# A change to a kernel

A Trainium2 kernel in Tile for eight cores. Each change is traced through the code before it is run; then its result is given, and at the end why.

## The inputs

From the reference program:

~~~python
D_MODEL = 1024
BATCH = 1
SEQ = 256
DEPTH = 1
HG_HEADS = 4
HG_DK = 128
HG_DV = 128
HG_KEY_WIDTH = HG_HEADS * HG_DK
HG_WIDTH = HG_HEADS * HG_DV
HG_CHUNK = 64
MB_HEADS = 8
MB_DH = 64
MB_WIDTH = MB_HEADS * MB_DH
MB_BLOCK = 256
MB_TOPK = 3
MB_QCHUNK = 16
REL_BUCKETS = 32
REL_MAX_DIST = 128
N_GROUPS = 4
EXPERTS_PER_GROUP = 8
N_EXPERTS = N_GROUPS * EXPERTS_PER_GROUP
TOP_K = 2
EXPERT_HIDDEN = 512
MOE_BLOCK = 128
DN_ALPHA = (2.0 * DEPTH) ** 0.25
DN_BETA = (8.0 * DEPTH) ** -0.25
NORM_EPS = 1e-5
IN_SIZES = (HG_KEY_WIDTH, HG_KEY_WIDTH, HG_WIDTH, HG_WIDTH, MB_WIDTH, MB_WIDTH, MB_WIDTH, D_MODEL, D_MODEL)
IN_COLS = sum(IN_SIZES)
kernel_name = 'hybrid_hgrn2_moba_hmoe_block'
_drawn_inputs = setup_float32
def setup_float32(seed: int = 0) -> dict:
    key = jax.random.key(0)
    ks = jax.random.split(key, 20)
    f32 = jnp.float32
    L = DEPTH
    def normal(k, shape, std):
        return jax.random.normal(k, shape, f32) * std
    col_scale = jnp.concatenate([jnp.full((n,), s, f32) for n, s in
                                 zip(IN_SIZES, (1.0, 1.0, DN_BETA, 1.0, 1.0, 1.0, DN_BETA, 1.0, 1.0))])
    return {
        'x': normal(ks[0], (BATCH, SEQ, D_MODEL), 1.0),
        'w_in': normal(ks[1], (L, D_MODEL, IN_COLS), D_MODEL ** -0.5) * col_scale,
        'b_in': normal(ks[2], (L, IN_COLS), 0.02),
        'lb_logits': normal(ks[3], (L + 1, HG_KEY_WIDTH), 0.5),
        'hg_norm_g': 1.0 + normal(ks[4], (L, HG_WIDTH), 0.1),
        'rel_bias': normal(ks[5], (REL_BUCKETS, MB_HEADS), 0.5),
        'w_proj_a': normal(ks[6], (L, HG_WIDTH, D_MODEL), DN_BETA * HG_WIDTH ** -0.5),
        'w_proj_b': normal(ks[7], (L, MB_WIDTH, D_MODEL), DN_BETA * MB_WIDTH ** -0.5),
        'w_out': normal(ks[8], (L, D_MODEL, D_MODEL), DN_BETA * D_MODEL ** -0.5),
        'ln1_g': 1.0 + normal(ks[9], (L, D_MODEL), 0.1),
        'ln1_b': normal(ks[10], (L, D_MODEL), 0.02),
        'w_group': normal(ks[11], (L, D_MODEL, N_GROUPS), D_MODEL ** -0.5),
        'b_group': normal(ks[12], (L, N_GROUPS), 0.01),
        'w_expert': normal(ks[13], (L, D_MODEL, N_EXPERTS), D_MODEL ** -0.5),
        'b_expert': normal(ks[14], (L, N_EXPERTS), 0.01),
        'w_gate_up': normal(ks[15], (L, N_EXPERTS, D_MODEL, 2 * EXPERT_HIDDEN), D_MODEL ** -0.5),
        'w_down': normal(ks[16], (L, N_EXPERTS, EXPERT_HIDDEN, D_MODEL), DN_BETA * EXPERT_HIDDEN ** -0.5),
        'ln2_g': 1.0 + normal(ks[17], (L, D_MODEL), 0.1),
        'ln2_b': normal(ks[18], (L, D_MODEL), 0.02),
    }
def setup_float32(seed=0):
    import zlib
    import numpy as np
    out = dict(_drawn_inputs(seed))
    spreads = {}
    factors = {'b_in': 4.448,
     'lb_logits': 6.653,
     'hg_norm_g': 3.82,
     'rel_bias': 4.593,
     'b_group': 15.424,
     'b_expert': 22.48,
     'ln2_b': 2.925}
    for name, (base, spread) in spreads.items():
        noise = np.random.default_rng([zlib.crc32(name.encode()), seed]).standard_normal(out[name].shape)
        drawn = base * np.exp(spread * noise) if base else spread * noise
        out[name] = __import__('jax').numpy.asarray(drawn.astype(out[name].dtype))
    for name, factor in factors.items():
        out[name] = (out[name] * factor).astype(out[name].dtype)
    return out
def setup_inputs():
    return {k: jnp.asarray(v).astype(jnp.bfloat16) for k, v in setup_float32(0).items()}
~~~

## The kernel

This version passes the check below.

~~~python
import contextlib
import math
import ml_dtypes
import numpy as np
import concourse.bass as bass
from concourse import mybir
BF = mybir.dt.bfloat16
F32 = mybir.dt.float32
ALU = mybir.AluOpType
ACTF = mybir.ActivationFunctionType
AX = mybir.AxisListType
ALPHA = 2.0 ** 0.25
EPS = 1e-5
LEVELS = (64, 32, 16, 8, 4, 2, 1)
CAP = 64
DEPTH = 4
N0, N1, N2, N3 = 6, 7, 4, 3
N4 = 48 - N0 - N1 - N2 - N3
GROUPS = [list(range(8))]
def input_shard_spec():
    A = ("core_a", "core_b", "hbm")
    return {
        "w_gate_up": (None, A, None, None),
        "w_down": (None, A, None, None),
        "w_out": (None, A, None),
        "w_proj_a": (None, None, A),
        "w_proj_b": (None, None, A),
    }
def _bucket(d):
    if d < 16:
        return d
    v = np.float32(np.log(np.float32(d) / np.float32(16))) / np.float32(math.log(128 / 16)) * np.float32(16)
    return min(16 + int(np.float32(v)), 31)
def _tables():
    cols, off = [], {}
    def put(name, arr):
        off[name] = sum(c.shape[1] for c in cols)
        cols.append(arr.reshape(128, -1).astype(np.float32))
    mk = np.zeros((32, 6, 32))
    for l, h in enumerate(LEVELS[2:]):
        for s in range(32):
            for t in range(32):
                if s // (2 * h) == t // (2 * h) and s % (2 * h) < h <= t % (2 * h):
                    mk[s, l, t] = 1
    mk[:, 5, :] = np.eye(32)
    put("mask", np.tile(mk.reshape(32, 192), (4, 1)))
    sel = np.zeros((128, 2, 2, 16))
    for r in range(128):
        for ql in range(2):
            sel[r, ql, ql, r % 16] = 1
    put("sel", sel)
    st = np.zeros((128, 128))
    for m in range(128):
        for n in range(128):
            if m // 64 == n // 64 and m % 16 == n % 16:
                st[m, n] = 1.0 / 1024
    put("seltok", st)
    oh = np.zeros((128, 384))
    for i in range(384):
        if i >= 128:
            oh[_bucket(i - 128), i] = 1
        else:
            oh[32, i] = -1e30
    put("oh", oh[:, ::-1])
    rw = np.zeros((128, 128))
    for m in range(128):
        rw[m // 16, m] = 1
    put("rows", rw)
    return np.concatenate(cols, 1).astype(ml_dtypes.bfloat16), off
def kernel(tc, ins, outs):
    nc = tc.nc
    out = outs[0]
    V, S, G, T, Q = nc.vector, nc.scalar, nc.gpsimd, nc.tensor, nc.sync
    tab, off = _tables()
    NT = tab.shape[1]
    tab_d = nc.inline_tensor(tab, name="k_tab")
    SYNC = mybir.DependencyInfo(mybir.DependencyClass.Sync, mybir.DependencyReason.DATA)
    def dep(a, b, why):
        tc.add_manual_dep(a.ins, b.ins.name, SYNC, reason=why)
    with (
        tc.tile_pool(name="w", bufs=1) as wp,
        tc.tile_pool(name="s", bufs=1) as sp,
        tc.tile_pool(name="ps", bufs=8, space=bass.MemoryType.PSUM) as pp,
        tc.tile_pool(name="dr", bufs=1, space=bass.MemoryType.DRAM) as dp,
    ):
        def sb(name, shape, dt=F32, tag=None):
            return sp.tile(shape, dt, name=name, tag=tag or name)
        def psf(name):
            return pp.tile([128, 512], F32, name=name, tag="ps")
        def psb(name):
            return pp.tile([128, 1024], BF, name=name, tag="ps")
        with contextlib.ExitStack() as ctx:
            hgA = sb("hgA", [128, 8, 128], BF)
            mbA = sb("mbA", [128, 4, 256], BF)
            p1r = sb("p1r", [128, 2, 1024], BF)
            x1n = sb("x1n", [128, 8, 256], BF)
            cA = sb("cA", [128, 2, 32])
            p2r = sb("p2r", [128, 2, 1024], BF)
            x2n = sb("x2n", [128, 8, 256], BF)
            recvs = [hgA, mbA, p1r, x1n, cA, p2r, x2n]
            ctx.enter_context(tc.manual_schedule())
            cc = ctx.enter_context(tc.collective(replica_groups=GROUPS, shared_outs=[r[:] for r in recvs], sems=10))
            se = cc.sems
            def xchg(k, dst, src, **kw):
                inc = cc.remote_dma_broadcast_einops(dst, src, remote_sem=se[k], **kw)
                cc.wait_inc(se[k], inc, acquire=[dst])
            S.preload_act_table_set("natural_log_exp_and_others")
            x = sb("x", [128, 2, 1024], BF)
            cst = sb("cst", [128, NT], BF)
            wi = wp.tile([128, 8, 960], BF, name="wi")
            bi = sb("bi", [1, 960], BF)
            ones = sb("ones", [128, 512], BF)
            xsrc = ins["x"][0].rearrange("(a p) d -> p a d", p=128)
            win = ins["w_in"][0]
            loads = []
            def paced(o, i, lag=3):
                c = Q.dma_start(out=o, in_=i)
                if len(loads) >= lag:
                    dep(c, loads[-lag], "keep the queues short")
                loads.append(c)
            def load_t(eng, name, w):
                eng.dma_start(out=cst[:, off[name] : off[name] + w], in_=tab_d[:, off[name] : off[name] + w])
            wgu = wp.tile([128, 4, 8, 1024], BF, name="wgu")
            rows = wgu[0:1, 3].rearrange("o k n -> o (k n)")
            lbr, ngr_, bir = rows[:, 0:1024], rows[:, 1024:1536], rows[:, 1536:7168]
            rbf = sb("rbf", [33, 8], BF)
            G.memset(rbf[:], 1.0)
            S.dma_start(out=x[:, 0], in_=xsrc[:, 0])
            Q.dma_start(out=lbr.rearrange("o (s n) -> o s n", s=2), in_=ins["lb_logits"][:, :].unsqueeze(0))
            S.dma_start(out=x[:, 1], in_=xsrc[:, 1])
            Q.dma_start(out=bir, in_=ins["b_in"][0:1, :])
            pq = nc.sync.partition_id()
            S.dma_start(out=rbf[0:32, :], in_=ins["rel_bias"][:, :])
            S.dma_start(out=cst[0:33, off["oh"] : off["oh"] + 512], in_=tab_d[0:33, off["oh"] : off["oh"] + 512])
            S.dma_start(out=ngr_, in_=ins["hg_norm_g"][0:1, :])
            tms = sb("tms", [128, 128])
            G.iota(tms[:], pattern=[[1, 128]], base=0, channel_multiplier=-1, allow_small_or_imprecise_dtypes=True)
            V.memset(ones[:], 1.0)
            ident = sb("ident", [128, 128], BF)
            V.tensor_scalar(ident[:], tms[:], 0.0, None, ALU.is_equal)
            ident = ident[:]
            mown = sb("mown", [128, 8, 128], BF)
            V.tensor_scalar(mown[:, 7], tms[:], 0.0, None, ALU.is_ge)
            for l, h in enumerate(LEVELS):
                c_ = mown[:, 7].rearrange("p (n w) -> p n w", w=2 * h)
                V.tensor_tensor(out=mown[:, l].rearrange("p (n w) -> p n w", w=2 * h), in0=c_, in1=c_[:, :, h - 1 : h].broadcast_to([128, 64 // h, 2 * h]), op=ALU.not_equal)
            pv = nc.vector.partition_id()
            hv = pv // 2
            mprev = sb("mprev", [128, 128], BF)
            ltri = sb("ltri", [128, 128], BF)
            V.tensor_scalar(mprev[:], tms[:], 0.0, None, ALU.is_lt)
            V.tensor_scalar(ltri[:], tms[:], 0.0, None, ALU.is_gt)
            head = pq // 2
            segs, pos = {}, 0
            for name, base, n in (
                ("i", 1024 + head * 128, 128), ("f", 512 + head * 128, 128), ("g", 1536 + head * 128, 128),
                ("q", head * 128, 128), ("v", 3072 + pq * 64, 64), ("mq", 2048 + pq * 64, 64),
                ("mk", 2560 + pq * 64, 64), ("ga", 3584 + pq * 128, 128), ("gb", 4608 + pq * 128, 128),
            ):
                segs[name] = (pos, n, base)
                pos += n
            boff = {"q": 0, "f": 128, "i": 256, "g": 384, "mq": 512, "mk": 576, "v": 640, "ga": 704, "gb": 832}
            def load_w(name):
                p0, n, base = segs[name]
                paced(wi[:, :, p0 : p0 + n], win[:, bass.ds(base, n)].rearrange("(k p) n -> p k n", p=128))
            load_w("f")
            load_w("q")
            Asb = sb("Asb", [128, 128], BF)
            G.memset(Asb[:], 0.0)
            nhalf = sb("nhalf", [128, 1])
            G.memset(nhalf[:], -0.5)
            epsr = sb("epsr", [128, 2])
            G.memset(epsr[:, 0:1], 0.0)
            G.memset(epsr[:, 1:2], EPS)
            par = sb("par", [128, 2])
            G.iota(par[:], pattern=[[1, 2]], base=0, channel_multiplier=0, allow_small_or_imprecise_dtypes=True)
            onef = sb("onef", [1, 128])
            G.memset(onef[:], 1.0)
            lnr = sb("lnr", [8, 4, 256], BF)
            for n, nm_ in enumerate(("ln1_g", "ln1_b", "ln2_g", "ln2_b")):
                ap0 = ins[nm_][0:1, :]
                G.dma_start(out=lnr[:, n, :], in_=bass.AP(ap0.tensor, ap0.offset, [[0, 2], [256, 4], [1, 256]]))
            wr = sb("wr", [128, 4, 2, 36], BF)
            wrg = sb("wrg", [128, 4, 2, 4], BF)
            wre = sb("wre", [128, 4, 2, 32], BF)
            G.dma_start(out=wrg[:].rearrange("p q h e -> p q (h e)"), in_=ins["w_group"][0].rearrange("(q p h) e -> p q (h e)", q=4, h=2))
            G.dma_start(out=wre[:].rearrange("p q h e -> p q (h e)"), in_=ins["w_expert"][0].rearrange("(q p h) e -> p q (h e)", q=4, h=2))
            br = sb("br", [1, 36], BF)
            G.dma_start(out=br[:, 0:4], in_=ins["b_group"][0:1, :])
            G.dma_start(out=br[:, 4:36], in_=ins["b_expert"][0:1, :])
            load_w("mq")
            load_w("mk")
            load_w("i")
            load_w("v")
            load_w("g")
            load_w("ga")
            load_w("gb")
            wpa = wp.tile([128, 4, 128], BF, name="wpa")
            wpb = wp.tile([128, 4, 128], BF, name="wpb")
            wo = wp.tile([128, 1024], BF, name="wo")
            paced(wpa[:], ins["w_proj_a"][0].rearrange("(h p) n -> p h n", p=128))
            paced(wpb[:], ins["w_proj_b"][0].rearrange("(p j) n -> p j n", j=4))
            paced(wo[:], ins["w_out"][0])
            wd = wp.tile([128, 4, 4, 1024], BF, name="wd")
            chunks, parts = [], []
            for e in range(4):
                gu = ins["w_gate_up"][0, e].rearrange("(k p) n -> p k n", p=128)
                dn = ins["w_down"][0, e].rearrange("(k p) n -> p k n", p=128)
                for c in range(8):
                    parts.append((wgu[:, e, c], gu[:, c]))
                for c in range(4):
                    if e < 3:
                        parts.append((wd[:, e, c], dn[:, c]))
                    else:
                        k, n_ = slice(c % 2 * 2, c % 2 * 2 + 2), slice(c // 2 * 512, c // 2 * 512 + 512)
                        parts.append((wd[:, e, k, n_], dn[:, k, n_]))
            def stream(n, after=None):
                for i in range(n):
                    o, s_ = parts[len(chunks)]
                    c = Q.dma_start(out=o, in_=s_)
                    if i == 0 and after is not None:
                        dep(c, after, "leave the queues to the exchange")
                    prev = (loads + chunks)[-DEPTH]
                    dep(c, prev, "pace the weight stream")
                    chunks.append(c)
            stream(N0)
            jf = sb("jf", [128, 1])
            def warm(n):
                pw = psf("pwm")
                for _ in range(n):
                    T.matmul(pw[:], lhsT=ones[:, 0:128], rhs=ones[:], start=True, stop=True)
            warm(4)
            xT = sb("xT", [128, 8, 256], BF)
            def x_t(a):
                for kh in range(2):
                    pt_ = psb("xtp")
                    for k in range(4):
                        kk_ = 4 * kh + k
                        T.transpose(pt_[:, k * 128 : (k + 1) * 128], x[:, a, kk_ * 128 : (kk_ + 1) * 128], ident)
                    eng = V.tensor_copy if kh == 0 else S.copy
                    eng(xT[:, 4 * kh : 4 * kh + 4, a * 128 : (a + 1) * 128], pt_[:, 0:512].rearrange("p (k t) -> p k t", k=4))
            x_t(0)
            lbd = sb("lbd1", [1, 2, 128])
            l0 = lbr[:, bass.ds(hv * 128, 128)]
            l1 = lbr[:, bass.ds(hv * 128 + 512, 128)]
            V.tensor_tensor(out=lbd[:, 0], in0=l1, in1=l0, op=ALU.subtract)
            V.tensor_tensor(out=lbd[:, 1], in0=l0, in1=l1, op=ALU.subtract)
            V.tensor_scalar(lbd[:], lbd[:], 40.0, None, ALU.min)
            rbt = sb("rbt", [33, 1], BF)
            V.tensor_copy(rbt[:], rbf[:, bass.ds(pv, 1)])
            x_t(1)
            xO = sb("xO", [128, 8, 128], BF)
            V.tensor_copy(xO[:], xT[:, :, bass.ds((pv % 2) * 128, 128)])
            for b0, r0, n_, w_, d_ in ((0, 0, 4, 128, hv * 128), (512, 2048, 3, 64, pv * 64), (704, 3584, 2, 128, pv * 128)):
                src_ = bir[:, r0 : r0 + n_ * (512 if r0 < 3584 else 1024)].rearrange("o (s n) -> o s n", s=n_)
                V.tensor_copy(bi[0:1, b0 : b0 + n_ * w_].rearrange("o (s n) -> o s n", s=n_), src_[:, :, bass.ds(d_, w_)])
            V.tensor_copy(jf[:], par[:, bass.ds(pv % 2, 1)])
            ngr = sb("ngr", [1, 128], BF)
            V.tensor_copy(ngr[:], ngr_[:, bass.ds(hv * 128, 128)])
            def proj_tok(o, lhs, name):
                p0, n, _ = segs[name]
                for k in range(8):
                    T.matmul(o, lhsT=lhs[:, k], rhs=wi[:, k, p0 : p0 + n], start=(k == 0), stop=False)
                T.matmul(o, lhsT=ones[0:1, 0:128], rhs=bi[0:1, boff[name] : boff[name] + n], start=False, stop=True)
            def proj_col(o, rhs, name, ntok):
                p0, n, _ = segs[name]
                for k in range(8):
                    T.matmul(o, lhsT=wi[:, k, p0 : p0 + n], rhs=rhs[:, k], start=(k == 0), stop=False)
                T.matmul(o, lhsT=bi[0:1, boff[name] : boff[name] + n], rhs=ones[0:1, 0:ntok], start=False, stop=True)
            x0 = xT[:, :, 0:128]
            x1_ = xT[:, :, 128:256]
            def b2(ap, n):
                return ap.unsqueeze(1).broadcast_to([ap.shape[0], n, ap.shape[1]])
            def fl(ap):
                return ap.rearrange("p a b -> p (a b)")
            BIGE = float(2.0**62)
            S.activation(lbd[:], lbd[:], ACTF.Exp)
            S.activation(lbd[:], lbd[:], ACTF.Ln, bias=1.0)
            S.activation(lbd[:], lbd[:], ACTF.Exp, scale=-1.0)
            warm(1)
            pf = psf("pf")
            proj_tok(pf[:, 128:256], x0, "f")
            proj_tok(pf[:, 0:128], xO, "f")
            ef = sb("ef", [128, 2, 128])
            S.activation(fl(ef[:]), pf[:, 0:256], ACTF.Exp, scale=-1.0)
            V.tensor_scalar(ef[:], ef[:], BIGE, None, ALU.min)
            plb = psf("plb")
            T.matmul(plb[:, 0:256], lhsT=onef[:], rhs=fl(lbd[:]), start=True, stop=True)
            lb_ = plb[:, 0:128]
            oml = sb("oml", [128, 128])
            S.copy(oml[:], plb[:, 128:256])
            ohp = psf("ohp")
            o_ = off["oh"]
            T.matmul(ohp[:, 0:384], lhsT=rbt[:].broadcast_to([33, 128]), rhs=cst[0:33, o_ : o_ + 384], start=True, stop=True)
            png = psf("png")
            T.matmul(png[:, 0:128], lhsT=ones[0:1, 0:128], rhs=ngr[:], start=True, stop=True)
            L1 = sb("L1", [128, 2, 128])
            L2 = sb("L2", [128, 2, 128])
            tl = sb("tl", [128, 2, 128])
            V.tensor_tensor(out=tl[:], in0=ef[:], in1=b2(lb_, 2), op=ALU.mult)
            S.activation(L1[:], ef[:], ACTF.Ln, bias=1.0)
            S.activation(L2[:], tl[:], ACTF.Ln, bias=1.0)
            wrow = sb("wrow", [128, 384], BF)
            V.tensor_copy(wrow[:], ohp[:, 0:384])
            load_t(G, "mask", 192 + 64 + 128)
            tb = sb("tb", [128, 256], BF)
            w0 = wrow[0:1, :]
            G.dma_start(out=tb[:], in_=bass.AP(w0.tensor, w0.offset + 127, [[384, 1], [-1, 128], [1, 256]]))
            pqt = psf("pqt")
            proj_col(pqt[:, 0:128], xO, "q", 128)
            lf = sb("lf", [128, 2, 128])
            lhi = sb("lhi", [128, 2, 128], BF)
            llo = sb("llo", [128, 2, 128], BF)
            V.tensor_tensor(out=lf[:], in0=L2[:], in1=L1[:], op=ALU.subtract)
            V.tensor_copy(lhi[:], lf[:])
            V.tensor_tensor(out=llo[:], in0=lf[:], in1=lhi[:], op=ALU.subtract)
            rf = sb("rf", [128, 2, 128])
            S.activation(rf[:], L1[:], ACTF.Exp, scale=-1.0)
            G.tensor_tensor(out=ef[:], in0=ef[:], in1=b2(oml[:], 2), op=ALU.mult)
            xs = sb("xs", [128, 256], BF)
            xr4 = ins["x"][0].rearrange("(a s p) (q f) -> s a q p f", a=2, s=8, q=4)
            pg_ = nc.gpsimd.partition_id()
            for a in range(2):
                G.dma_start(out=xs[64 * a : 64 * a + 64, :], in_=xr4[bass.ds(pg_, 1), a][0])
            seltok = sb("seltok", [128, 128])
            G.tensor_copy(seltok[:], cst[:, off["seltok"] : off["seltok"] + 128])
            G.tensor_copy(wr[:, :, :, 0:4], wrg[:])
            G.tensor_copy(wr[:, :, :, 4:36], wre[:])
            iota = sb("iota", [128, CAP])
            G.iota(iota[:], pattern=[[1, CAP]], base=-1000, channel_multiplier=0, allow_small_or_imprecise_dtypes=True)
            eq = sb("eq", [128, 128])
            S.activation(eq[:], pqt[:, 0:128], ACTF.Exp, scale=-1.0)
            V.tensor_scalar(eq[:], eq[:], BIGE, None, ALU.min)
            S.activation(eq[:], eq[:], ACTF.Ln, bias=1.0)
            S.activation(eq[:], eq[:], ACTF.Exp, scale=-1.0)
            kb = sb("kb", [128, 2, 128], BF)
            V.tensor_tensor(out=kb[:], in0=ef[:], in1=rf[:], op=ALU.mult)
            qT = sb("qT", [128, 128], BF)
            V.tensor_tensor(out=qT[:], in0=pqt[:, 0:128], in1=eq[:], op=ALU.mult)
            pm = psf("pm")
            proj_col(pm[0:64, 0:256], xT, "mq", 256)
            E = sb("E", [128, 9, 128], BF)
            QE = sb("QE", [128, 8, 128], BF)
            KE = sb("KE", [128, 7, 128], BF)
            for hlf in (1, 0):
                pe = psf("pe")
                for src, st in ((lhi, True), (llo, False)):
                    T.matmul(pe[:], lhsT=src[:, 0], rhs=fl(mown[:, 4 * hlf : 4 * hlf + 4]), start=st, stop=not st)
                S.activation(fl(E[:, 4 * hlf : 4 * hlf + 4]), pe[:], ACTF.Exp)
                if hlf:
                    pk = psb("pk")
                    for a in range(2):
                        T.transpose(pk[:, a * 128 : (a + 1) * 128], kb[:, a], ident)
                    kT = sb("kT", [128, 2, 128], BF)
                    V.tensor_copy(fl(kT[:]), pk[:, 0:256])
            pe = psf("pe")
            for src, st in ((lhi, True), (llo, False)):
                T.matmul(pe[:, 0:128], lhsT=src[:, 1], rhs=mprev[:], start=st, stop=not st)
            S.activation(E[:, 8], pe[:, 0:128], ACTF.Exp)
            proj_col(pm[0:64, 256:512], xT, "mk", 256)
            V.tensor_tensor(out=QE[:, 4:8], in0=E[:, 4:8], in1=b2(qT[:], 4), op=ALU.mult)
            V.tensor_tensor(out=KE[:, 4:7], in0=E[:, 4:7], in1=b2(kT[:, 0], 3), op=ALU.mult)
            V.tensor_tensor(out=QE[:, 0:4], in0=E[:, 0:4], in1=b2(qT[:], 4), op=ALU.mult)
            V.tensor_tensor(out=KE[:, 0:4], in0=E[:, 0:4], in1=b2(kT[:, 0], 4), op=ALU.mult)
            KP = sb("KP", [128, 128], BF)
            V.tensor_tensor(out=KP[:], in0=E[:, 8], in1=kT[:, 1], op=ALU.mult)
            mq = sb("mq", [64, 256], BF)
            mk = sb("mk", [64, 256], BF)
            S.mul(mq[:], pm[0:64, 0:256], 0.125)
            S.copy(mk[:], pm[0:64, 256:512])
            pS = psf("pS")
            for b in range(4):
                sl = slice(32 * b, 32 * b + 32)
                for l in range(6):
                    kl = KE[:, 2 + l, sl] if l < 5 else kT[:, 0, sl]
                    ql = QE[:, 2 + l, sl] if l < 5 else qT[:, sl]
                    T.matmul(pS[sl, l * 32 : l * 32 + 32], lhsT=kl, rhs=ql, start=True, stop=True, tile_position=(0, 32 * b))
            pA = psf("pA")
            T.matmul(pA[:, 0:128], lhsT=KP[:], rhs=QE[:, 7], start=True, stop=True)
            T.matmul(pA[0:64, 192:256], lhsT=KE[:, 0, 0:64], rhs=QE[:, 0, 64:128], start=True, stop=True)
            T.matmul(pA[0:32, 160:192], lhsT=KE[:, 1, 0:32], rhs=QE[:, 1, 32:64], start=True, stop=True)
            T.matmul(pA[64:96, 224:256], lhsT=KE[:, 1, 64:96], rhs=QE[:, 1, 96:128], start=True, stop=True)
            pz = psf("pz")
            T.matmul(pz[:, 0:128], lhsT=mq[:, 0:128], rhs=mk[:, 0:128], start=True, stop=False)
            T.matmul(pz[:, 0:128], lhsT=ident, rhs=tb[:, 128:256], start=False, stop=True)
            T.matmul(pz[:, 128:384], lhsT=mq[:, 128:256], rhs=mk[:], start=True, stop=False)
            T.matmul(pz[:, 128:384], lhsT=ident, rhs=tb[:], start=False, stop=True)
            pi = psf("pi")
            proj_tok(pi[:, 0:128], xO, "i")
            proj_tok(pi[:, 128:256], x0, "i")
            Sm = sb("Sm", [128, 6, 32])
            V.tensor_tensor(out=fl(Sm[:]), in0=pS[:, 0:192], in1=cst[:, off["mask"] : off["mask"] + 192], op=ALU.mult)
            AsT = sb("AsT", [128, 32], BF)
            with nc.allow_low_precision("one nonzero term per sum"):
                V.tensor_reduce(out=AsT[:], in_=Sm[:].rearrange("p a b -> p b a"), axis=AX.X, op=ALU.add)
            nm = sb("nm", [128, 2])
            V.tensor_reduce(out=nm[:, 0:1], in_=pz[:, 0:128], axis=AX.X, op=ALU.max, negate=True)
            V.tensor_reduce(out=nm[:, 1:2], in_=pz[:, 128:384], axis=AX.X, op=ALU.max, negate=True)
            APv = sb("APv", [128, 128], BF)
            S.mul(APv[:], pA[:, 0:128], jf[:])
            S.copy(Asb[0:64, 64:128], pA[0:64, 192:256])
            S.copy(Asb[0:32, 32:64], pA[0:32, 160:192])
            S.copy(Asb[64:96, 96:128], pA[64:96, 224:256])
            for b in range(4):
                sl = slice(32 * b, 32 * b + 32)
                S.copy(Asb[sl, sl], AsT[sl])
            pb = sb("pb", [128, 384], BF)
            rsum = sb("rsum", [128, 2])
            S.activation(pb[:, 0:128], pz[:, 0:128], ACTF.Exp, bias=nm[:, 0:1], accum_out=rsum[:, 0:1])
            S.activation(pb[:, 128:384], pz[:, 128:384], ACTF.Exp, bias=nm[:, 1:2], accum_out=rsum[:, 1:2])
            rr = sb("rr", [128, 2])
            V.reciprocal(rr[:], rsum[:])
            V.tensor_scalar(pb[:, 0:128], pb[:, 0:128], rr[:, 0:1], None, ALU.mult)
            V.tensor_scalar(pb[:, 128:384], pb[:, 128:384], rr[:, 1:2], None, ALU.mult)
            rs_ = sb("rs_", [128, 1])
            vi = sb("vi", [128, 2, 128], BF)
            S.copy(fl(vi[:]), pi[:, 0:256])
            pv_ = psf("pv")
            proj_tok(pv_[:, 0:64], x0, "v")
            proj_tok(pv_[:, 64:128], x1_, "v")
            pg = psf("pg")
            proj_tok(pg[:, 0:128], xO, "g")
            eg = sb("eg", [128, 128])
            S.activation(eg[:], pg[:, 0:128], ACTF.Exp, scale=-1.0)
            po = psf("po")
            T.matmul(po[:, 0:128], lhsT=APv[:], rhs=vi[:, 1], start=True, stop=False)
            T.matmul(po[:, 0:128], lhsT=Asb[:], rhs=vi[:, 0], start=False, stop=True)
            junk = sb("junk", [128, 128])
            ss = sb("ss", [128, 1])
            S.activation(junk[:], po[:, 0:128], ACTF.Square, accum_out=ss[:])
            V.tensor_scalar(eg[:], eg[:], BIGE, None, ALU.min)
            S.activation(eg[:], eg[:], ACTF.Ln, bias=1.0)
            S.activation(eg[:], eg[:], ACTF.Exp, scale=-1.0)
            V.tensor_scalar(ss[:], ss[:], 128 * EPS, None, ALU.add)
            G.tensor_tensor(out=rs_[:], in0=ss[:], in1=nhalf[:], op=ALU.pow)
            mv = sb("mv", [128, 2, 64], BF)
            V.tensor_copy(mv[:].rearrange("t a (j p) -> t a j p", j=4), pv_[:, 0:128].rearrange("t (a p j) -> t a j p", a=2, j=4))
            gg = sb("gg", [128, 128])
            V.tensor_tensor(out=gg[:], in0=pg[:, 0:128], in1=eg[:], op=ALU.mult)
            V.scalar_tensor_tensor(out=gg[:], in0=gg[:], scalar=128**0.5, in1=png[:, 0:128], op0=ALU.mult, op1=ALU.mult)
            on = sb("on", [128, 128], BF)
            V.scalar_tensor_tensor(out=on[:], in0=po[:, 0:128], scalar=rs_[:], in1=gg[:], op0=ALU.mult, op1=ALU.mult)
            def tanh_half(o, i):
                S.activation(o, i, ACTF.Tanh, scale=0.5)
            sg = []
            def gate(nmg):
                pgt = psf("pgt")
                proj_col(pgt[:, 0:256], xT, nmg, 256)
                t = sb("sg_" + nmg, [128, 256])
                tanh_half(t[:], pgt[:, 0:256])
                sg.append(t)
            gate("ga")
            ppt = psb("ppt")
            for c in range(3):
                T.transpose(ppt[:, c * 128 : (c + 1) * 128], pb[:, c * 128 : (c + 1) * 128], ident)
            pT = sb("pT", [128, 384], BF)
            V.tensor_copy(pT[:], ppt[:, 0:384])
            pmo = psf("pmo")
            T.matmul(pmo[0:64, 0:128], lhsT=mv[:, 0], rhs=pT[:, 0:128], start=True, stop=True)
            T.matmul(pmo[0:64, 128:256], lhsT=mv[:, 0], rhs=pT[:, 128:256], start=True, stop=False)
            T.matmul(pmo[0:64, 128:256], lhsT=mv[:, 1], rhs=pT[:, 256:384], start=False, stop=True)
            mo_ = sb("mo_", [64, 256], BF)
            mo_i = V.tensor_copy(mo_[:], pmo[0:64, 0:256])
            pot = psb("pot")
            T.transpose(pot[:, 0:128], on[:], ident)
            hg = sb("hg", [128, 128], BF)
            hg_i = V.tensor_copy(hg[:], pot[:, 0:128])
            gate("gb")
            p1 = sb("p1", [128, 2, 1024], BF, "p12")
            x1b = sb("x1b", [128, 256], BF)
            cw = sb("cw", [32, 32])
            x2b = sb("x2b", [128, 256], BF)
            lnp = sb("lnp", [128, 4, 256], BF)
            xa = sb("xa", [128, 256], F32, "tl")
            xah = sb("xah", [128, 256], BF)
            xal = sb("xal", [128, 256], BF)
            def layer_norm(n, src, hi, lo):
                ps, pst = psf("pl"), psf("pst")
                sq, sm_, mv_ = (sb("ln%d%s" % (n, c), [128, w]) for c, w in (("q", 1), ("s", 1), ("m", 4)))
                jk, jd = sb("ln%dj" % n, [128, 256], F32, "lnjk"), sb("ln%dd" % n, [128, 256], F32, "lnjd")
                v = ps[:, 0:256]
                T.matmul(v, lhsT=ident, rhs=hi, start=True, stop=False, skip_group_check=True)
                T.matmul(v, lhsT=ident, rhs=lo, start=False, stop=False, skip_group_check=True)
                for qh in range(2):
                    for a in range(2):
                        for ql in range(2):
                            c0 = (2 * qh + ql) * 256
                            b0 = 64 * a + 32 * qh
                            T.matmul(ps[b0 : b0 + 32, 0:256], lhsT=cst[:, off["sel"] + 32 * ql : off["sel"] + 32 * ql + 32],
                                     rhs=src[:, a, c0 : c0 + 256], start=False, stop=(ql == 1), tile_position=(0, b0), skip_group_check=True)
                S.activation(jk[:], v, ACTF.Square, accum_out=sq[:])
                V.tensor_scalar(jd[:], v, 1.0, 0.0, ALU.mult, ALU.add, accum_out=sm_[:])
                T.matmul(pst[:, 1:2], lhsT=seltok[:], rhs=sq[:], start=True, stop=True)
                T.matmul(pst[:, 0:1], lhsT=seltok[:], rhs=sm_[:], start=True, stop=True)
                V.tensor_tensor(out=mv_[:, 0:2], in0=pst[:, 0:2], in1=epsr[:], op=ALU.add)
                V.scalar_tensor_tensor(out=mv_[:, 2:3], in0=mv_[:, 0:1], scalar=mv_[:, 0:1], in1=mv_[:, 1:2], op0=ALU.mult, op1=ALU.subtract, reverse1=True)
                G.tensor_tensor(out=mv_[:, 3:4], in0=mv_[:, 2:3], in1=nhalf[:], op=ALU.pow)
                V.scalar_tensor_tensor(out=jd[:], in0=v, scalar=mv_[:, 0:1], in1=lnp[:, n], op0=ALU.subtract, op1=ALU.mult)
                return jd[:], mv_[:, 3:4]
            xchg(1, mbA[:], mo_[:], repeat="R (j p) f -> S (R p) j f", sizes={"p": 16})
            xchg(0, hgA[:], hg[:], repeat="R p f -> S p R f")
            G.tensor_scalar(xa[:], xs[:], ALPHA, None, ALU.mult)
            G.tensor_copy(xah[:], xa[:])
            G.tensor_tensor(out=xal[:], in0=xa[:], in1=xah[:], op=ALU.subtract)
            stream(N1, mo_i)
            pya = psf("pya")
            for h in range(4):
                T.matmul(pya[:, 0:256], lhsT=wpa[:, h], rhs=hgA[:, 2 * h : 2 * h + 2].rearrange("p a b -> p (a b)"), start=(h == 0), stop=(h == 3))
            pyb = psf("pyb")
            for h in range(4):
                T.matmul(pyb[:, 0:256], lhsT=wpb[:, h], rhs=mbA[:, h], start=(h == 0), stop=(h == 3))
            u1 = sb("u1", [128, 256], F32, "lf")
            u2 = sb("u2", [128, 256])
            ub = sb("ub", [128, 256], BF)
            for a in range(2):
                c = slice(128 * a, 128 * a + 128)
                V.scalar_tensor_tensor(out=u1[:, c], in0=sg[0][:, c], scalar=1.0, in1=pya[:, c], op0=ALU.add, op1=ALU.mult)
                V.scalar_tensor_tensor(out=u2[:, c], in0=sg[1][:, c], scalar=1.0, in1=pyb[:, c], op0=ALU.add, op1=ALU.mult)
                V.tensor_tensor(out=ub[:, c], in0=u1[:, c], in1=u2[:, c], op=ALU.add)
            for h in range(2):
                plr = psf("plr")
                T.matmul(plr[:], lhsT=cst[0:8, off["rows"] : off["rows"] + 128], rhs=lnr[:, 2 * h : 2 * h + 2].rearrange("p a b -> p (a b)"), start=True, stop=True)
                V.tensor_copy(lnp[:, 2 * h : 2 * h + 2].rearrange("p a b -> p (a b)"), plr[:])
            for hf in range(2):
                for a in range(2):
                    po2 = psf("po2")
                    T.matmul(po2[:], lhsT=ub[:, a * 128 : (a + 1) * 128], rhs=wo[:, hf * 512 : hf * 512 + 512], start=True, stop=True)
                    o_p1 = p1[:, a, hf * 512 : hf * 512 + 512]
                    if a == 0:
                        S.mul(o_p1, po2[:], 0.5)
                    else:
                        p1_i = V.tensor_scalar(o_p1, po2[:], 0.5, None, ALU.mult)
                h = slice(hf * 512, hf * 512 + 512)
                xchg((2, 3)[hf], p1r[:, :, h], p1[:, :, h], rearrange="R (S p) a f -> S (R p) a f")
            stream(N2, p1_i)
            t1, r1 = layer_norm(0, p1r, xah[:], xal[:])
            x1_i = V.scalar_tensor_tensor(out=x1b[:], in0=t1, scalar=r1, in1=lnp[:, 1], op0=ALU.mult, op1=ALU.add)
            xchg(4, x1n[:], x1b[:], repeat="R (b p) f -> S (R p) b f", sizes={"p": 16})
            stream(N3, x1_i)
            x1f = sb("x1f", [128, 256], F32, "ef")
            V.scalar_tensor_tensor(out=x1f[:], in0=t1, scalar=r1, in1=lnp[:, 1], op0=ALU.mult, op1=ALU.add)
            px = psb("px")
            for hf in range(2):
                T.transpose(px[:, hf * 128 : hf * 128 + 128], x1b[:].rearrange("p (t h) -> p h t", h=2)[:, hf], ident)
            xt1 = sb("xt1", [128, 4, 2, 2, 16], BF)
            S.copy(xt1[:], px[:, 0:256].rearrange("p (h a q t) -> p q h a t", h=2, a=2, q=4))
            plg = psf("plg")
            for q in range(4):
                for hf in range(2):
                    T.matmul(plg[0:32, 0:36], lhsT=xt1[:, q, hf].rearrange("p a t -> p (a t)"), rhs=wr[:, q, hf], start=(q == 0 and hf == 0), stop=False)
            T.matmul(plg[0:32, 0:36], lhsT=ones[0:1, 0:32], rhs=br[:], start=False, stop=True)
            lg = plg[0:32, 0:36]
            warm(8)
            rt = sb("rt", [32, 8])
            V.tensor_reduce(out=rt[:, 1:2], in_=lg[:, 0:4], axis=AX.X, op=ALU.max, negate=True)
            ge = sb("ge", [32, 4])
            S.activation(ge[:], lg[:, 0:4], ACTF.Exp, bias=rt[:, 1:2], accum_out=rt[:, 2:3])
            gm = sb("gm", [32, 4])
            V.tensor_scalar(gm[:], lg[:, 0:4], rt[:, 1:2], 0.0, ALU.add, ALU.is_lt)
            em = sb("em", [32, 4, 8])
            V.scalar_tensor_tensor(out=em[:], in0=gm[:].unsqueeze(2).broadcast_to([32, 4, 8]), scalar=-1e30, in1=lg[:, 4:36].rearrange("p (g e) -> p g e", g=4), op0=ALU.mult, op1=ALU.add)
            m8 = sb("m8", [32, 8])
            emf = em[:].rearrange("p g e -> p (g e)")
            V.max(out=m8[:], in_=emf)
            V.tensor_scalar(rt[:, 3:4], m8[:, 0:1], -1.0, None, ALU.mult)
            ee = sb("ee", [32, 32])
            S.activation(ee[:], emf, ACTF.Exp, bias=rt[:, 3:4])
            nu = sb("nu", [32, 32])
            V.scalar_tensor_tensor(out=nu[:], in0=emf, scalar=m8[:, 1:2], in1=ee[:], op0=ALU.is_ge, op1=ALU.mult, accum_out=rt[:, 4:5])
            V.tensor_tensor(out=rt[:, 5:6], in0=rt[:, 4:5], in1=rt[:, 2:3], op=ALU.mult)
            V.reciprocal(rt[:, 6:7], rt[:, 5:6])
            cw_i = V.tensor_scalar(cw[:], nu[:], rt[:, 6:7], None, ALU.mult)
            xchg(5, cA[:], cw[:], repeat="R (a p) e -> S (R p) a e", sizes={"p": 16})
            xc = sb("xc", [128, 256], F32, "rf")
            G.tensor_scalar(xc[:], x1f[:], ALPHA, None, ALU.mult)
            xch = sb("xch", [128, 256], BF)
            xcl = sb("xcl", [128, 256], BF)
            G.tensor_copy(xch[:], xc[:])
            G.tensor_tensor(out=xcl[:], in0=xc[:], in1=xch[:], op=ALU.subtract)
            stream(N4, cw_i)
            S.preload_act_table_set("silu_and_others")
            cm = sb("cm", [128, 2, 4])
            V.tensor_copy(cm[:], cA[:, :, bass.ds(pv * 4, 4)])
            slb = sb("slb", [128, 8], BF)
            cmf = cm[:].rearrange("p a e -> p (a e)")
            V.tensor_scalar(slb[:], cmf, 0.0, None, ALU.is_gt)
            pp_ = psf("pp_")
            lt = ltri[:]
            T.matmul(pp_[:, 0:4], lhsT=lt, rhs=slb[:, 0:4], start=True, stop=True)
            T.matmul(pp_[:, 4:8], lhsT=lt, rhs=slb[:, 4:8], start=True, stop=False)
            T.matmul(pp_[:, 4:8], lhsT=ones[:, 0:128], rhs=slb[:, 0:4], start=False, stop=True)
            pos_ = sb("pos_", [128, 8])
            V.scalar_tensor_tensor(out=pos_[:], in0=slb[:], scalar=-1000.0, in1=pp_[:, 0:8], op0=ALU.mult, op1=ALU.add)
            P = sb("P", [128, 8, CAP], BF)
            V.tensor_tensor(out=P[:], in0=iota[:].unsqueeze(1).broadcast_to([128, 8, CAP]), in1=pos_[:].unsqueeze(2).broadcast_to([128, 8, CAP]), op=ALU.is_equal)
            PW = sb("PW", [128, 8, CAP], BF, "E")
            G.tensor_tensor(out=PW[:], in0=P[:], in1=cmf.unsqueeze(2).broadcast_to([128, 8, CAP]), op=ALU.mult)
            xg = sb("xg", [128, 8, 4 * CAP], BF, "xT")
            x1v = x1n[:].rearrange("p b f -> p (b f)")
            for d2 in range(4):
                pgx = psf("pgx")
                for d in (2 * d2, 2 * d2 + 1):
                    for a in range(2):
                        T.matmul(pgx[:, (d % 2) * 256 : (d % 2) * 256 + 256], lhsT=x1v[:, a * 1024 + d * 128 : a * 1024 + d * 128 + 128],
                                 rhs=P[:, 4 * a : 4 * a + 4].rearrange("p e c -> p (e c)"), start=(a == 0), stop=(a == 1))
                eng = S.copy if d2 % 2 else V.tensor_copy
                eng(xg[:, 2 * d2 : 2 * d2 + 2].rearrange("p a b -> p (a b)"), pgx[:])
            ppw = psb("ppw")
            for sh in range(2):
                for a in range(2):
                    T.transpose(ppw[:, (2 * sh + a) * 128 : (2 * sh + a + 1) * 128], PW[:, 4 * a + 2 * sh : 4 * a + 2 * sh + 2].rearrange("p e c -> p (e c)"), ident)
            pwT = sb("pwT", [128, 4, 128], BF, "KE")
            V.tensor_copy(pwT[:].rearrange("p a b -> p (a b)"), ppw[:, 0:512])
            p2 = sb("p2", [128, 2, 1024], BF, "p12")
            ysb = sb("ysb", [128, 2, 1024], BF, "x")
            ht = sb("ht", [128, 4, 4, CAP], BF, "QE")
            def gate_up(e, fill=0):
                pgu = psf("pgu")
                for k in range(8):
                    for m in range(8):
                        T.matmul(pgu[:, m * 64 : m * 64 + 64], lhsT=wgu[:, e, k, m * 128 : m * 128 + 128], rhs=xg[:, k, e * 64 : e * 64 + 64], start=(k == 0 and m == 0), stop=(k == 7), skip_group_check=True)
                    if fill and k >= 4:
                        warm(fill)
                sl = sb("sl%d" % e, [128, 256], F32, ("lbd", "lbB", "L1", "L2")[e])
                S.activation(sl[:], pgu[:, 0:256], ACTF.Silu)
                V.tensor_tensor(out=ht[:, e].rearrange("p a b -> p (a b)"), in0=pgu[:, 256:512], in1=sl[:], op=ALU.mult)
            def down(py, e, hf):
                b0 = 64 * (e % 2)
                for kt in range(4):
                    T.matmul(py[b0 : b0 + 64, :], lhsT=ht[:, e, kt], rhs=wd[:, e, kt, hf * 512 : hf * 512 + 512], start=(kt == 0), stop=(kt == 3), tile_position=(0, b0))
            def ycopy(py, sh, hf):
                eng = S.copy if hf == 0 else V.tensor_copy
                eng(ysb[:, sh, hf * 512 : hf * 512 + 512], py[:])
            gate_up(0)
            gate_up(1)
            for hf in range(2):
                py = psf("py")
                down(py, 0, hf)
                down(py, 1, hf)
                ycopy(py, 0, hf)
            gate_up(2)
            pcs = [psf("pc") for _ in range(4)]
            for i in range(4):
                T.matmul(pcs[i][:], lhsT=pwT[:, i // 2], rhs=ysb[:, 0, i % 2 * 512 : i % 2 * 512 + 512], start=True, stop=False)
            pys = [psf("py") for _ in range(2)]
            for hf in range(2):
                down(pys[hf], 2, hf)
            gate_up(3, 1)
            warm(3)
            for hf in range(2):
                h = slice(hf * 512, hf * 512 + 512)
                down(pys[hf], 3, hf)
                S.copy(ysb[:, 1, hf * 512 : hf * 512 + 256], pys[hf][:, 0:256])
                V.tensor_copy(ysb[:, 1, hf * 512 + 256 : hf * 512 + 512], pys[hf][:, 256:512])
                for a in range(2):
                    T.matmul(pcs[2 * a + hf][:], lhsT=pwT[:, 2 + a], rhs=ysb[:, 1, h], start=False, stop=True)
                    eng = S.copy if a == 0 else V.tensor_copy
                    eng(p2[:, a, h], pcs[2 * a + hf][:])
                xchg((6, 7)[hf], p2r[:, :, h], p2[:, :, h], rearrange="R (S p) a f -> S (R p) a f")
            t2, r2 = layer_norm(2, p2r, xch[:], xcl[:])
            for a in range(2):
                h = slice(64 * a, 64 * a + 64)
                V.scalar_tensor_tensor(out=x2b[h], in0=t2[h], scalar=r2[h], in1=lnp[h, 3], op0=ALU.mult, op1=ALU.add)
                xchg((8, 9)[a], x2n[:, 4 * a : 4 * a + 4], x2b[h], repeat="R (b p) f -> S (R p) b f", sizes={"p": 16})
        for a in range(2):
            (Q, S)[a].dma_start(out=out[0, a * 128 : (a + 1) * 128, :], in_=x2n[:, 4 * a : 4 * a + 4].rearrange("p q f -> p (q f)"))
~~~

## The check

Each version is built for the chip and then run in the instruction-level simulator with its race detector on. The run must end, and the outputs must be finite and agree with the reference within bounds. A version can fail by a data race, a semaphore race, a deadlock, NaN or inf, wrong values, a read of memory that it has not written, or a refusal by the build. The simulator fills memory that was never written with NaN and refuses most reads of bytes that still belong to an earlier tile. Tile gives a tile its slot at its first write; tiles of one tag take their slots in the order in which the code first writes them, while other ready work may be reordered; a deadlock over slots is found when the kernel is built. The race detector takes semaphore waits and drains, with what follows from them, as order. Queue order serves between TensorE's matmuls and transposes, except in the row-tile case below; on another engine it does not order a compute instruction's write after an earlier compute instruction's read, whatever the distance. It also counts as data races, when nothing orders them, two engines on one PSUM bank and 32-partition quadrant, reads included; two matmuls from different row tiles of one tiling mode into one bank and quadrant; and two Pool instructions in which different Q7 cores both read or both write the same 16 partitions, the cores being counted from each operand's start partition. A wait on an engine's compute instruction covers its earlier compute instructions. Most reads of SBUF or PSUM bytes last written under another tensor's name are refused, padding included.

## Change 1, to the kernel above

~~~diff
--- before.py
+++ after.py
@@ -589,10 +589,15 @@
             T.matmul(pp_[:, 0:4], lhsT=lt, rhs=slb[:, 0:4], start=True, stop=True)
             T.matmul(pp_[:, 4:8], lhsT=lt, rhs=slb[:, 4:8], start=True, stop=False)
             T.matmul(pp_[:, 4:8], lhsT=ones[:, 0:128], rhs=slb[:, 0:4], start=False, stop=True)
+            pcn = psf("pcn")
+            for a in range(2):
+                T.matmul(pcn[:, 0:4], lhsT=ones[:, 0:128], rhs=slb[:, 4 * a : 4 * a + 4], start=(a == 0), stop=(a == 1))
             pos_ = sb("pos_", [128, 8])
             V.scalar_tensor_tensor(out=pos_[:], in0=slb[:], scalar=-1000.0, in1=pp_[:, 0:8], op0=ALU.mult, op1=ALU.add)
             P = sb("P", [128, 8, CAP], BF)
             V.tensor_tensor(out=P[:], in0=iota[:].unsqueeze(1).broadcast_to([128, 8, CAP]), in1=pos_[:].unsqueeze(2).broadcast_to([128, 8, CAP]), op=ALU.is_equal)
+            most = sb("most", [128, 1], mybir.dt.int32)
+            V.tensor_reduce(out=most[:], in_=pcn[:, 0:4], axis=AX.X, op=ALU.max)
             PW = sb("PW", [128, 8, CAP], BF, "E")
             G.tensor_tensor(out=PW[:], in0=P[:], in1=cmf.unsqueeze(2).broadcast_to([128, 8, CAP]), op=ALU.mult)
             xg = sb("xg", [128, 8, 4 * CAP], BF, "xT")
@@ -614,23 +619,55 @@
             p2 = sb("p2", [128, 2, 1024], BF, "p12")
             ysb = sb("ysb", [128, 2, 1024], BF, "x")
             ht = sb("ht", [128, 4, 4, CAP], BF, "QE")
-            def gate_up(e, fill=0):
+            def gate_up(e, fill=0, xg_=xg, ht_=ht):
                 pgu = psf("pgu")
                 for k in range(8):
                     for m in range(8):
-                        T.matmul(pgu[:, m * 64 : m * 64 + 64], lhsT=wgu[:, e, k, m * 128 : m * 128 + 128], rhs=xg[:, k, e * 64 : e * 64 + 64], start=(k == 0 and m == 0), stop=(k == 7), skip_group_check=True)
+                        T.matmul(pgu[:, m * 64 : m * 64 + 64], lhsT=wgu[:, e, k, m * 128 : m * 128 + 128], rhs=xg_[:, k, e * 64 : e * 64 + 64], start=(k == 0 and m == 0), stop=(k == 7), skip_group_check=True)
                     if fill and k >= 4:
                         warm(fill)
                 sl = sb("sl%d" % e, [128, 256], F32, ("lbd", "lbB", "L1", "L2")[e])
                 S.activation(sl[:], pgu[:, 0:256], ACTF.Silu)
-                V.tensor_tensor(out=ht[:, e].rearrange("p a b -> p (a b)"), in0=pgu[:, 256:512], in1=sl[:], op=ALU.mult)
-            def down(py, e, hf):
+                V.tensor_tensor(out=ht_[:, e].rearrange("p a b -> p (a b)"), in0=pgu[:, 256:512], in1=sl[:], op=ALU.mult)
+            def down(py, e, hf, ht_=ht):
                 b0 = 64 * (e % 2)
                 for kt in range(4):
-                    T.matmul(py[b0 : b0 + 64, :], lhsT=ht[:, e, kt], rhs=wd[:, e, kt, hf * 512 : hf * 512 + 512], start=(kt == 0), stop=(kt == 3), tile_position=(0, b0))
+                    T.matmul(py[b0 : b0 + 64, :], lhsT=ht_[:, e, kt], rhs=wd[:, e, kt, hf * 512 : hf * 512 + 512], start=(kt == 0), stop=(kt == 3), tile_position=(0, b0))
             def ycopy(py, sh, hf):
                 eng = S.copy if hf == 0 else V.tensor_copy
                 eng(ysb[:, sh, hf * 512 : hf * 512 + 512], py[:])
+            def more(rnd):
+                pos2 = sb("pos2", [128, 8])
+                V.tensor_scalar(pos2[:], pos_[:], -float(CAP * rnd), None, ALU.add)
+                P2 = sb("P2", [128, 8, CAP], BF)
+                V.tensor_tensor(out=P2[:], in0=iota[:].unsqueeze(1).broadcast_to([128, 8, CAP]), in1=pos2[:].unsqueeze(2).broadcast_to([128, 8, CAP]), op=ALU.is_equal)
+                PW2 = sb("PW2", [128, 8, CAP], BF)
+                V.tensor_tensor(out=PW2[:], in0=P2[:], in1=cmf.unsqueeze(2).broadcast_to([128, 8, CAP]), op=ALU.mult)
+                wi2 = wp.tile([128, 8, 960], BF, name="wi2", tag="wi")
+                xg2, ysb2 = wi2[:, :, 0:256], wi2[:, :, 256:512].rearrange("p (s k) n -> p s k n", s=2)
+                for d in range(8):
+                    pgx = psf("pgx")
+                    for a in range(2):
+                        T.matmul(pgx[:, 0:256], lhsT=x1v[:, a * 1024 + d * 128 : a * 1024 + d * 128 + 128],
+                                 rhs=P2[:, 4 * a : 4 * a + 4].rearrange("p e c -> p (e c)"), start=(a == 0), stop=(a == 1))
+                    V.tensor_copy(xg2[:, d], pgx[:, 0:256])
+                ppw = psb("ppw")
+                for sh in range(2):
+                    for a in range(2):
+                        T.transpose(ppw[:, (2 * sh + a) * 128 : (2 * sh + a + 1) * 128], PW2[:, 4 * a + 2 * sh : 4 * a + 2 * sh + 2].rearrange("p e c -> p (e c)"), ident)
+                pwT2 = sb("pwT2", [128, 4, 128], BF)
+                V.tensor_copy(pwT2[:].rearrange("p a b -> p (a b)"), ppw[:, 0:512])
+                ht2 = sb("ht2", [128, 4, 4, CAP], BF)
+                for e in range(4):
+                    gate_up(e, xg_=xg2, ht_=ht2)
+                for sh in range(2):
+                    for hf in range(2):
+                        py = psf("py")
+                        down(py, 2 * sh, hf, ht2)
+                        down(py, 2 * sh + 1, hf, ht2)
+                        V.tensor_copy(ysb2[:, sh, 2 * hf : 2 * hf + 2], py[:].rearrange("p (k n) -> p k n", k=2))
+                    for i in range(4):
+                        T.matmul(pcs[i][:], lhsT=pwT2[:, 2 * sh + i // 2], rhs=ysb2[:, sh, i % 2 * 2 : i % 2 * 2 + 2], start=False, stop=False)
             gate_up(0)
             gate_up(1)
             for hf in range(2):
@@ -645,6 +682,10 @@
             pys = [psf("py") for _ in range(2)]
             for hf in range(2):
                 down(pys[hf], 2, hf)
+            n_most = nc.values_load(most[0:1, 0:1], engines=[mybir.EngineType.PE, mybir.EngineType.Activation, mybir.EngineType.DVE], min_val=0, max_val=256)
+            with tc.If(n_most > CAP):
+                for rnd in range(1, 256 // CAP):
+                    more(rnd)
             gate_up(3, 1)
             warm(3)
             for hf in range(2):
~~~

### Trace

1. Hunks in order.
   - Hunk 1 adds PSUM tile `pcn` (tag "ps", one bank) with two matmuls into columns 0:4, and the int32 SBUF tile `most`, written by a VectorE max.
   - Hunk 2 gives `gate_up` and `down` parameters `xg_` and `ht_` with the old defaults. It also defines `more(rnd)`, which uses SBUF tiles `pos2`, `P2`, `PW2`, `pwT2`, `ht2`, a second tile `wi2` on tag "wi", PSUM tiles `pgx`, `ppw`, `pgu`, `py`, and accumulation into `pcs`.
   - Hunk 3 loads `most` into registers on PE, Activation and DVE, then places three `more` calls under `tc.If(n_most > CAP)`.

2. The count. `lhsT=ones[:, 0:128]` with `rhs=slb[:, 4 * a : 4 * a + 4]` sums 128 tokens per half. a=0 has start, a=1 has stop, so every partition of `pcn[:, 0:4]` holds four expert counts, each at most 256. `ones` is fully memset and `slb` is written by `V.tensor_scalar(slb[:], ...)` just before. The reduce reads 4 fp32 columns of one PSUM operand and writes one int32. Is that a low-precision accumulation? The existing guarded reduce is an `add` into bf16; this one is a `max` whose values are whole numbers up to 256. The Trainium skill does not say how the builder treats it; the arithmetic is exact.

3. The register load. `most[0:1, 0:1]` is written under its own name before `values_load`, and Tile sees that write and the reads. The bounds 0 and 256 contain every count. Which engines have work in the body? T (matmul, transpose), V (tensor ops) and S (the Silu in `gate_up`). `fill` stays 0 and no G or Q instruction occurs. That is exactly the list PE, Activation, DVE.

4. SBUF space, padded to 32 bytes per partition.
   - Pool w: 15360 + 65536 + 1024 + 1024 + 2048 + 32768 = 117760.
   - The seven receive tiles: 2048 + 2048 + 4096 + 4096 + 256 + 4096 + 4096 = 20736.
   - The other old tiles in pool s, with shared tags counted at their maximum: `x` through `br` 16352; `jf` through `oml` adds up to 25376; `L1` through `iota` to 34080; `eq` through `mk` to 43296; `Sm` through `hg` to 51456; `p12` through `lnp` to 58752; `xah` through `xcl` to 65600; `cm` through `P` to 66720; tags "lbd" and "lbB" to 68768.
   - Old total: 207264.
   - New: `most` 32, `pos2` 32, `P2` 1024, `PW2` 1024, `pwT2` 1024, `ht2` 2048, which is 5184. New total: 212448.
   - The Trainium skill's SBUF page leaves about 208 KiB after the descriptor scratch, that is about 212,800. The margin is about 400 bytes. It fits, narrowly; `wi2` adds nothing because it shares the "wi" slot.

5. Could `wi2` overwrite live data, or be read unwritten? The last use of `wi` is the projection in `gate("gb")`, long before, and Tile makes the slot wait on its accessors. Within `wi2`, the eight copies `xg2[:, d]` cover columns 0:256 of all eight rows. `ysb2` views columns 256:512 as [128, 2, 4, 256]; for sh=0, hf=0 writes k 0:2 and hf=1 writes k 2:4, and only then are the `pcs` matmuls for that sh issued. sh=1 does the same on rows 4:8. Columns 512:960 are never read. Rounds 2 and 3 each allocate the tile again and repeat all writes. Every byte read has a writer under the right name.

6. PSUM slots at the If. `pcs` holds 4 and `pys` holds 2, all first written before the block, so 2 of 8 remain. `pp_` and `pcn` have readers earlier in the code and are released. Inside a round the tiles are pgx ×8, ppw, pgu ×4, py ×4, each evacuated by V or S from inputs that need no later tile. At e=0, `pgu` needs one slot; at sh=0, `py` needs one and the other is free. After the block, `gate_up(3, 1)` needs `pgu` plus the `warm` tile: 6 + 2 = 8. No cycle over slots results.

7. Accumulation into `pcs`. The four `start=True, stop=False` matmuls stand before the If. The added ones are `start=False` on the same full [128, 512] bank, so they add, and the final ones with `stop=True` still follow. Nothing else with a start touches these banks. `pys` has expert 2 in partitions 0:64 and is untouched in the block. Index check: i=3 uses `pwT2[:, 2 * sh + 1]`, token half a=1, and column half `i % 2` = 1, matching the old `pcs[2 * a + hf]`.

8. Operand shapes. `rhs=ysb2[:, sh, 2:4]` is [128, 2, 256] with row step 960 elements, giving 512 moving columns, against the flat [128, 512] output. Is a two-level free pattern legal for a moving operand? The Trainium skill describes operands as several step and count pairs, so the hardware form exists; whether the builder compares dimensions rather than sizes is not on the printed lines. The copy into `ysb2` views `py` as [128, 2, 256] on both sides.

9. Numerics of the rounds. A chosen token at rank r has pos_ = r − 1000. Round 1 subtracts 64, so r=64 matches −1000, the first `iota` value, and r=127 matches −937. Round 3 subtracts 192 and covers ranks 192 to 255. An unchosen token stays at −192 or above, so it never matches. If no count exceeds 64 the block is skipped and the result is that of the old code.

10. Races and divergence. Could cores that branch differently hang? No `xchg` sits inside the block, so no peer waits on it. Reads of `wgu[:, 3]` and `wd[:, 3]` in the block depend on the weight stream, which Tile orders. In `down` the row tile is always 0 and K is 128; only column tiles differ (partitions 0 and 64), so the row-tile conflict cannot arise. Tags "lbd", "lbB", "L1" and "L2" are taken again by `sl0` to `sl3` in the rounds, each after its earlier reader.

11. Weighing. No certain fault appears. The remaining exposures are build refusals: about 400 bytes of space, the two-level moving operand, the int32 reduce output, and a conditional inside the manual schedule. The riskiest new access is `wi2` over the old `wi`, closed by the release of `wi` after its accessors and by the full writes of columns 0:512. The forecast is a pass, with a builder refusal as the main alternative.

Verdict before the run: it passes the check (chance of passing: 66 in 100).

### Result

The version deadlocked.

~~~text
concourse.bass_interp.DeadlockException: Deadlock detected!
Tile pgx_1045 (needed by I-1037, BassTileConditionalBlock from kernel.py::686) is waiting for a slot of tag 'ps' of pool 'ps' (bufs=8); only 6 of that tag's slots are held (by pc_1007, pc_1008, pc_1009, pc_1010, py_1015, py_1016), but this control-flow block can't start until as many are free as its body uses.
If the tiles on a line above must be live at the same time, raise bufs= for their tag or give some of them another tag.
Core 0, ins I-2140, InstMatmult from kernel.py::626 deadlocked waiting for instruction I-1037, BassTileConditionalBlock from kernel.py::686 to start in instruction I-2140
Core 0, ins I-2140, InstMatmult from kernel.py::626 deadlocked waiting for instruction I-2126, InstMatmult from kernel.py::635 to start in instruction I-2140
Core 0, ins I-2141, InstMatmult from kernel.py::626 deadlocked waiting for instruction I-2140, InstMatmult from kernel.py::626 to start in instruction I-2141
Core 0, ins I-2141, InstMatmult from kernel.py::626 deadlocked waiting for instruction I-2126, InstMatmult from kernel.py::635 to start in instruction I-2141
Core 0, ins I-2142, InstMatmult from kernel.py::626 deadlocked waiting for instruction I-2141, InstMatmult from kernel.py::626 to start in instruction I-2142
Core 0, ins I-2143, InstMatmult from kernel.py::626 deadlocked waiting for instruction I-2140, InstMatmult from /op
~~~

## Trying a fix

The message says that `pgx_1045`, needed by conditional block I-1037, waits for tag 'ps': 6 of its 8 slots are held, four by `pcs` and two by `pys`, and the block cannot start until as many slots are free as its body uses. Those six are first written before `with tc.If(n_most > CAP):` and read after it, so two are free. One call of `more` makes 8 `pgx`, 1 `ppw`, 4 `pgu` and 4 `py`: 17 tiles, or 51 over three rounds. The block claims more than two. The new `psf` and `psb` calls reached inside the If set this off; step 6 assumed slot-by-slot reuse from outside. The listing is cut at "InstMatmult from /op". A repair must bound the body at two slots. Two shared tiles do that without disturbing the held sums or adding banks.

~~~diff
--- before.py
+++ after.py
@@ -620,6 +620,7 @@
             ysb = sb("ysb", [128, 2, 1024], BF, "x")
             ht = sb("ht", [128, 4, 4, CAP], BF, "QE")
-            def gate_up(e, fill=0, xg_=xg, ht_=ht):
-                pgu = psf("pgu")
+            def gate_up(e, fill=0, xg_=xg, ht_=ht, pgu=None):
+                if pgu is None:
+                    pgu = psf("pgu")
                 for k in range(8):
                     for m in range(8):
@@ -637,5 +638,5 @@
                 eng = S.copy if hf == 0 else V.tensor_copy
                 eng(ysb[:, sh, hf * 512 : hf * 512 + 512], py[:])
-            def more(rnd):
+            def more(rnd, pgx, ppw):
                 pos2 = sb("pos2", [128, 8])
                 V.tensor_scalar(pos2[:], pos_[:], -float(CAP * rnd), None, ALU.add)
@@ -647,10 +648,8 @@
                 xg2, ysb2 = wi2[:, :, 0:256], wi2[:, :, 256:512].rearrange("p (s k) n -> p s k n", s=2)
                 for d in range(8):
-                    pgx = psf("pgx")
                     for a in range(2):
                         T.matmul(pgx[:, 0:256], lhsT=x1v[:, a * 1024 + d * 128 : a * 1024 + d * 128 + 128],
                                  rhs=P2[:, 4 * a : 4 * a + 4].rearrange("p e c -> p (e c)"), start=(a == 0), stop=(a == 1))
                     V.tensor_copy(xg2[:, d], pgx[:, 0:256])
-                ppw = psb("ppw")
                 for sh in range(2):
                     for a in range(2):
@@ -660,8 +659,8 @@
                 ht2 = sb("ht2", [128, 4, 4, CAP], BF)
                 for e in range(4):
-                    gate_up(e, xg_=xg2, ht_=ht2)
+                    gate_up(e, xg_=xg2, ht_=ht2, pgu=pgx)
                 for sh in range(2):
                     for hf in range(2):
-                        py = psf("py")
+                        py = pgx
                         down(py, 2 * sh, hf, ht2)
                         down(py, 2 * sh + 1, hf, ht2)
@@ -685,6 +684,7 @@
             n_most = nc.values_load(most[0:1, 0:1], engines=[mybir.EngineType.PE, mybir.EngineType.Activation, mybir.EngineType.DVE], min_val=0, max_val=256)
             with tc.If(n_most > CAP):
+                pgx2, ppw2 = psf("pgx2"), psb("ppw2")
                 for rnd in range(1, 256 // CAP):
-                    more(rnd)
+                    more(rnd, pgx2, ppw2)
             gate_up(3, 1)
             warm(3)
~~~

The body now makes one fp32 and one bf16 PSUM tile, so two slots beside the six held give exactly 8. Each reuse of the fp32 tile follows its evacuation, which Tile orders through the tile's accesses, and begins with `start=True`. No SBUF tile is added, so the trace's total stands. The exact fit leaves no margin, and a fault in the conditional, such as its bufs=1 tags or the register load, may have been hidden. Chance of passing: 77 in 100.

The patched version passed the check.

The pass, not repeated on a chip, confirms that two PSUM tiles in the body fit beside the six held. It does not show that any count exceeded `CAP`, so the extra rounds may not have executed. The patch cures the fault and keeps the rounds; inside them each use of a shared tile now waits for the one before it. "A repair must bound the body at two slots" is too strong: with the block placed before `pys`, four slots would be free.

## Why change 1 failed

The rule comes from the message: a control-flow block starts only when its whole demand on a tag is free. The six tiles are finished by code that stands behind the block, so waiting cannot free a slot. Before the change there was no block, and each tile waited for just one slot, which the last use of an earlier tile freed. How the builder works out a body's demand is not printed.

On a chip. The build stops while the instructions are being ordered, so no program exists and nothing reaches a chip.

The trace in hindsight. Step 6 went wrong. It counted the demand as in straight-line code: "At e=0, `pgu` needs one slot; at sh=0, `py` needs one and the other is free." That a slot can pass from one tile to a later one inside the block is not the error, since the patched version still allocates `wi2` in each of three rounds on the one-slot tag "wi". The error is the unchecked assumption that the body would make do with the two slots that happened to be free. Its conclusion, "No cycle over slots results", is therefore false, and step 11 left the PSUM slots out of its list of remaining exposures.

The step had both sides at hand: 2 free slots, and 17 separately allocated tiles in a round. The number of tiles is not itself the demand, but it was a reason to doubt that two slots would do.

The patched version keeps the new SBUF tiles, the two-level `ysb2` operand, the int32 max and the conditional inside the manual schedule. None of the exposures listed in step 11 stopped the check.

To carry over. When a control-flow block is put between the first write and the last use of tiles of some tag, count the slots those tiles hold and compare the rest with what the block's body needs of that tag as one unit. Do not count on the body shrinking its use to the slots that are free: make it fit, for example by allocating few tiles of that tag inside the block and reusing them explicitly, or place the block where fewer slots are held.
